# A change to a kernel

A Trainium2 kernel in raw Bass. Each change is traced through the code before it is run; then its result is given, and at the end why.

## The inputs

From the reference program:

~~~python
D_MODEL = 1024
BATCH = 1
SEQ = 256
DEPTH = 2
N_META = 16
MIX_WIDTH = D_MODEL
DIFF_WIDTH = MIX_WIDTH // 2
FOX_WIDTH = MIX_WIDTH - DIFF_WIDTH
DIFF_QK_DIM = 64
DIFF_V_DIM = 2 * DIFF_QK_DIM
DIFF_HEADS = DIFF_WIDTH // DIFF_V_DIM
FOX_HEAD_DIM = 64
FOX_HEADS = FOX_WIDTH // FOX_HEAD_DIM
ROPE_THETA = 10000.0
Q_BLOCK = 128
NORM_EPS = 1e-6
SPLITS = (DIFF_HEADS * 2 * DIFF_QK_DIM, DIFF_HEADS * 2 * DIFF_QK_DIM, DIFF_WIDTH, DIFF_WIDTH,
          FOX_WIDTH, FOX_WIDTH, FOX_WIDTH, FOX_WIDTH, FOX_HEADS)
PROJ_WIDTH = sum(SPLITS)
CHUNK = 64
D_POOL = D_MODEL // 4
POOL_WINDOWS = (2, 4, 8, 16)
N_POOL_GROUPS = len(POOL_WINDOWS)
POOL_GROUP = D_POOL // N_POOL_GROUPS
D_GMLP = 3 * D_MODEL // 8
GMLP_HEADS = 4
GMLP_HEAD_DIM = D_GMLP // GMLP_HEADS
GMLP_BLOCK = 128
D_CONV = D_MODEL - D_POOL - D_GMLP
CONV_WIDTH = 31
D_MIX = D_POOL + D_GMLP + D_CONV
D_IN = D_POOL + 2 * D_GMLP + 2 * D_CONV
D_FF = 2816
N_EXPERTS = 8
TOP_K = 2
D_FF_EXPERT = 3584
EPS = 1e-6
def setup_inputs(seed=0):
    out = dict(first_inputs(seed))
    for name, value in second_inputs(seed + 1).items():
        if name != "x":
            out[name + "_2"] = value
    return out
def setup_inputs(seed=0):
    import zlib
    import numpy as np
    out = dict(_drawn_inputs(seed))
    spreads = {}
    factors = {'subln_g': 2.887, 'conv_ln_b_2': 3.626, 'conv_pw_b_2': 2.805}
    for name, (base, spread) in spreads.items():
        noise = np.random.default_rng([zlib.crc32(name.encode()), seed]).standard_normal(out[name].shape)
        drawn = base * np.exp(spread * noise) if base else spread * noise
        out[name] = __import__('jax').numpy.asarray(drawn.astype(out[name].dtype))
    for name, factor in factors.items():
        out[name] = (out[name] * factor).astype(out[name].dtype)
    return out
~~~

## The kernel

This version passes the check below. Parts that the changes do not touch are left out, as marked.

~~~python
from contextlib import ExitStack
import numpy as np
import concourse.bass as bass
from concourse import mybir
F32 = mybir.dt.float32
F32R = mybir.dt.float32r
U32 = mybir.dt.uint32
I32 = mybir.dt.int32
ACT = mybir.ActivationFunctionType
ALU = mybir.AluOpType
AXX = mybir.AxisListType.X
P = 128
D = 1024
KD = D // P
META, SEQ = 16, 256
LEN = META + SEQ
LAYERS = 2
EPS = 1e-6
LAMBDA_INIT = [0.8 - 0.6 * float(np.exp(-0.3 * layer)) for layer in range(LAYERS)]
DIFF_HEADS, FOX_HEADS, HEAD = 4, 8, 64
FOX_AT = 32
FOX_K = FOX_AT + FOX_HEADS
# ... lines 23 to 66 left out
PROJ_U = 17
# ... lines 68 to 81 left out
TURNS = len(TURN_USES)
RAW, RING = 6, 3
POOL_T, GM_HEADS, GM_DIM, CONV_T, TAPS = 2, 4, 96, 3, 31
MIX_T = POOL_T + GM_HEADS + CONV_T
# ... lines 86 to 93 stand in the diff
XS_MIX = XS_FFN + KD
LEAD = 4
TOP_K = 2
FAR = 1000.0
REC = 4
SELECT_C, SLOT_C = 4, 2
# ... lines 100 to 107 stand in the diff
EXPERTS, CHUNKS, CHUNK = 8, 7, 512
UM = 6 * CHUNKS
UNIT_MIX = [LAYERS * U1, LAYERS * U1 + len(U2) + len(UF)]
UNIT_FF = UNIT_MIX[0] + len(U2)
UNIT_MOE = UNIT_MIX[1] + len(U2)
assert U1 % RAW == 0 and UM % RAW == 0 and RAW % RING == 0
POOL_WINDOWS = (2, 4, 8, 16)
PADC = TAPS - 1
PADP = max(POOL_WINDOWS)
MIX_NORM, FFN_NORM, MOE_NORM = (2, 4), 3, 5
MIX_SUM = (2, 3)
# ... lines 119 to 130 left out
EXPERT_UNITS = expert_units()
# ... lines 132 to 142 left out
def build_program(nc, io):
    ctx = ExitStack()
    with ctx:
# ... lines 146 to 153 left out
        bank = [ctx.enter_context(nc.psum_tensor(f"bank{i}", [P, 512], F32)) for i in range(8)]
# ... lines 155 to 157 left out
        uhi = sb("uhi", [P, KD, LEN], F32R)
        ulo = sb("ulo", [P, KD, LEN], F32R)
# ... lines 160 to 165 left out
        fin = sb("fin", [P, SEQ])
# ... lines 167 to 173 left out
        xT = zs[:, :, 0:SEQ]
        ident = sb("ident", [P, P])
        mean_d = sb("mean_d", [P, P])
        mean_h = sb("mean_h", [P, P])
        mean_c = sb("mean_c", [P, P])
        ones = sb("ones", [P, P])
        eps = sb("eps", [P, 1])
        one = sb("one", [P, 1])
        warm = sb("warm", [P, 8])
        gains = sb("gains", [P, 8, KD])
        first = ExitStack()
        hT = sb("hT", [P, KD, LEN], scope=first)
        early = ExitStack()
# ... lines 187 to 228 left out
        wsT = sb("wsT", [P, LAYERS, GM_HEADS, P], scope=second)
        gmb = sb("gmb", [P, LAYERS, GM_HEADS, SEQ], scope=second)
        gmg = sb("gmg", [P, LAYERS, GM_HEADS * GM_DIM], scope=second)
        poolw = sb("poolw", [P, LAYERS, POOL_T, 64], scope=second)
        pools = sb("pools", [P, LAYERS, POOL_T], scope=second)
# ... lines 234 to 251 left out
        py = sb("py", [P, POOL_T, SEQ], scope=mixer)
        gu = sb("gu", [P, GM_HEADS, SEQ], scope=mixer)
        gv = sb("gv", [P, 2, GM_HEADS * GM_DIM], scope=mixer)
        gss = sb("gss", [P, 4, 2], scope=mixer)
        gz = sb("gz", [P, GM_HEADS, SEQ], scope=mixer)
        gvj = gz[:].rearrange("p h t -> p (h t)")[:, 0:2 * GM_HEADS * GM_DIM].rearrange("p (a c) -> p a c", a=2)
        mhi = sb("mhi", [P, MIX_T, SEQ], F32R, scope=mixer)
        mlo = sb("mlo", [P, MIX_T, SEQ], F32R, scope=mixer)
# ... lines 260 to 267 left out
        before = ExitStack()
# ... lines 269 to 307 left out
        unit_done = sem("unit_done")
# ... lines 309 to 313 left out
        lam_landed, par2_landed, par3_landed = sem("lam_landed"), sem("par2_landed"), sem("par3_landed")
# ... lines 315 to 332 left out
        taken, cv_taken, sig_ready = sem("taken"), sem("cv_taken"), sem("sig_ready")
        gmix_step, gmix_ready, gbias_ready = sem("gmix_step"), sem("gmix_ready"), sem("gbias_ready")
        fsq_ready, fin_step, fin_done, fsd_ready, frs_ready, xg_ready = (sem(n) for n in ("fsq_ready", "fin_step", "fin_done", "fsd_ready", "frs_ready", "xg_ready"))
        vsq_ready, vsd_ready, vrs_ready, vn_ready = sem("vsq_ready"), sem("vsd_ready"), sem("vrs_ready"), sem("vn_ready")
        z_done, zb_ready, gm_ready = sem("z_done"), sem("zb_ready"), sem("gm_ready")
        scan_ready, pool_step, pool_ready, pool_done = sem("scan_ready"), sem("pool_step"), sem("pool_ready"), sem("pool_done")
# ... lines 339 to 342 left out
        mhi_ready, mlo_ready = sem("mhi_ready"), sem("mlo_ready")
# ... lines 344 to 368 left out
        def split_hi(act, n, turn=0, per=0, columns=None):
            c = columns or unit_columns(n)
            act.wait_ge(raw_landed[n % RAW], turn * (16 * (per // RAW)) + 16 * (n // RAW + 1))
            if n >= RING:
                act.wait_ge(unit_done, turn * per + (n - RING + 1))
            act.activation(whi[:, n % RING, 0:c], raw[:, n % RAW, 0:c], ACT.Copy).then_inc(hi_ready, 1)
        def split_lo(dve, n, turn=0, per=0, columns=None):
            c = columns or unit_columns(n)
            dve.wait_ge(hi_ready, turn * per + (n + 1))
            dve.tensor_tensor(wlo[:, n % RING, 0:c], raw[:, n % RAW, 0:c], whi[:, n % RING, 0:c].bitcast(F32),
                              ALU.subtract).then_inc(lo_ready, 1)
        def unit_views(n, k):
            c = unit_columns(n)
            return [t[:, n % RING, 0:c].rearrange("p (k c) -> p k c", k=k) for t in (whi, wlo)]
        def three_pass(pe, out, s_hi, s_lo, m_hi, m_lo, start, stop, shared=False):
            pe.matmul(out, s_hi, m_hi, start=start, stop=False, skip_group_check=shared)
            pe.matmul(out, s_hi, m_lo, start=False, stop=False, skip_group_check=shared)
            return pe.matmul(out, s_lo, m_hi, start=False, stop=stop, skip_group_check=shared)
# ... lines 387 to 399 left out
        def tile_done(l, i):
            u, half = proj_place(i)
            if half == U1_TILES[u] - 1:
                return unit_done, l * U1 + (u + 1)
# ... lines 404 to 409 left out
        def by_token(L):
            return slice(META, LEN) if L == 0 else slice(0, SEQ)
        def tap_sum(c, k):
            return bank[5 + c][:, (k % 2) * SEQ:(k % 2 + 1) * SEQ]
# ... lines 414 to 420 stand in the diff
        def _(sp):
            load_unit(sp, 0)
            sp.dma_start(gains[:], io["gains"]).then_inc(in_landed, 16)
            for i in range(2):
                ks = slice(i * KD // 2, (i + 1) * KD // 2)
                sp.dma_start(hT[:, ks, :], io["hT"][:, ks, :]).then_inc(x_landed[i], 16)
# ... lines 427 to 434 left out
            for l in range(LAYERS):
                for j in range(RAW, U1 + RAW):
                    c = unit_columns(j) if j < U1 else max(unit_columns(j), unit_columns(UNIT_MIX[0] + j - U1))
                    src = io["w"][bass.ds(l * U1 + j, 1), :, 0:c].rearrange("a p c -> (a p) c")
# ... lines 439 to 441 left out
            for first_n, count in ((UNIT_FF, FF_T), (UNIT_FF + FF_T, 2 * KD)):
# ... lines 443 to 445 left out
                with sp.Fori(0, (count - LEAD) // RAW) as t:
                    for j in range(RAW):
                        src = io["w"][bass.ds(t * RAW + (n + j), 1), :, 0:unit_columns(n + j)].rearrange("a p c -> (a p) c")
# ... lines 449 to 453 left out
            def expert(it):
                for j in range(2, UM + 2):
                    e = it % EXPERTS if j < UM else (it + 1) % EXPERTS
                    src = io["wm"][bass.ds(e, 1), j % UM].rearrange("a p c -> (a p) c")
# ... lines 458 to 475 left out
        def _(pe):
            def square_sum(q, first=0, tiles=TOKEN_TILES):
                pe.wait_ge(acc_step, q * (KD - 1) + (KD - 1))
                pe.matmul(bank[7][:, 0:LEN], mean_d[:], acc, start=True, stop=True)
                for i in range(tiles):
                    at = LEN + 2 * i
# ... lines 482 to 487 left out
            def project(l, i):
                u, s = proj_place(i)
                hi, lo = unit_views(u, KD)
# ... lines 491 to 577 left out
            def meet_values(l, p):
                if p < DIFF_HEADS:
                    o, c, w, part = p, 0, P, 0
                else:
                    f = p - DIFF_HEADS
                    o, c, w, part = DIFF_HEADS + f // 2, HEAD * (f % 2), HEAD, HEAD * (f % 2)
# ... lines 584 to 594 left out
                pe.matmul(b[:, 2 * P:LEN], v2[:, o % 2, c:c + w], pt[0:META, i, at2:at2 + META], start=False, stop=True,
                          skip_group_check=True).then_inc(pv_done, 1)
# ... lines 597 to 600 left out
            def out_views(d):
                hi, lo = unit_views(PROJ_U + max(d - 1, 0), KD)
                cols = slice(P, 2 * P) if d == 1 else slice(0, P)
                return hi[:, :, cols], lo[:, :, cols]
            def out_early(l, d):
                hi, lo = out_views(d)
# ... lines 607 to 617 left out
            def out_last(l, d):
                hi, lo = out_views(d)
# ... lines 620 to 623 left out
                if d:
                    mm.then_inc(unit_done, 1)
            def out_whole(l, d):
                hi, lo = out_views(d)
# ... lines 628 to 631 left out
                mm.then_inc(unit_done, 1)
# ... lines 633 to 657 left out
            def mixer_tiles(L):
                n0 = UNIT_MIX[L]
                items = [(c, half * P, P) for c in range(CONV_T) for half in range(2)]
# ... lines 661 to 667 stand in the diff
                    hi, lo = unit_views(n0 + u, KD)
                    pe.wait_ge(lo_ready, n0 + u + 1)
                    for i in (a, b):
                        if i in freed:
                            pe.wait_ge(taken, freed[i])
                    for k in range(KD):
                        if a == 0:
# ... lines 675 to 682 stand in the diff
                for c in range(CONV_T):
# ... lines 684 to 690 stand in the diff
                    hi, lo = unit_views(n, KD // 2)
# ... lines 692 to 699 stand in the diff
                    mm.then_inc(unit_done, 1)
                tiles(8, 9)
                tiles(10, 11)
                if L == 0:
                    pe.wait_ge(par2_landed, 16 * PAR2)
# ... lines 705 to 754 stand in the diff
                for k in range(CONV_T):
                    pe.wait_ge(clo_ready, CONV_T * L + k + 1)
                for f in range(CONV_T):
                    for k in range(CONV_T):
# ... lines 759 to 771 stand in the diff
            def ffn_in(f, t=0):
                n = UNIT_FF + f
                hi, lo = unit_views(n, KD)
# ... lines 775 to 778 left out
                for k in range(KD):
                    if f == 0:
                        pe.wait_ge(ulo_ready, FFN_NORM * KD + k + 1)
                    for half in range(2):
                        cols = slice(half * P, (half + 1) * P)
                        mm = three_pass(pe, bank[2 * half + f % 2][:, 0:SEQ], hi[:, k, cols], lo[:, k, cols],
                                        uhi[:, k, 0:SEQ], ulo[:, k, 0:SEQ], k == 0, k == KD - 1)
                mm.then_inc(unit_done, 1)
            def ffn_out(d):
                if d >= 2:
                    pe.wait_ge(xs_ready, XS_FFN + d - 2)
                for half in range(2):
                    n = UNIT_FF + FF_T + 2 * d + half
                    hi, lo = unit_views(n, FF_HALF)
# ... lines 793 to 799 left out
                    mm.then_inc(unit_done, 1)
# ... lines 801 to 914 left out
        def _(act):
# ... lines 916 to 941 left out
            def root(q):
                act.wait_ge(ms_done, q + 1)
                n = LEN + 2 * (TOKEN_TILES if q < LAYERS else 2)
                act.activation(sd[:, 0:n], bank[7][:, 0:n], ACT.Sqrt, bias=eps2[:] if q == LAYERS else eps[:]).then_inc(sd_ready, 1)
# ... lines 946 to 974 left out
            def exp_map(l, m):
# ... lines 976 to 981 left out
                for t, (q0, rows, c0, keys) in enumerate(QTILES):
                    op = act.activation(ex[0:rows, m % 4, c0:c0 + keys], sm[0:rows, m % 2, c0:c0 + keys], ACT.Exp,
                                        bias=nmax[0:rows, m % 4, t:t + 1], scale=-1.0, accum_out=sums[0:rows, m % 4, t:t + 1])
# ... lines 985 to 1022 left out
            act.activation(gmix[:, 2, :], gains[:, 2, :], ACT.Square).then_inc(gmix_step, 1)
            act.wait_ge(gmix_step, 1)
            act.activation(gmix[:, 1, :], gmix[:, 2, :], ACT.Sqrt, bias=eps[:]).then_inc(gmix_step, 1)
            for l in range(LAYERS):
# ... lines 1027 to 1031 left out
                for s in range(SLOTS):
# ... lines 1033 to 1037 left out
                    if s == ROOT_SLOT:
                        act.wait_ge(turn_taken, l * TURNS + (TURN_USES["sums", DIFF_HEADS - 1] + 1))
                        act.activation(msb[:], msb[:], ACT.Sqrt, bias=eps[:]).then_inc(subsd_ready, 1)
# ... lines 1041 to 1050 left out
                act.activation(warm[:, 1:2], eps[:], ACT.Sqrt)
                for u in range(PROJ_U, U1):
                    if u < U1 - 1:
                        split_hi(act, u + 3, l, U1, UNITC if u + 3 >= U1 else None)
                    for d in out_tiles(u):
                        act.wait_ge(x_ready, l * KD + (d + 1))
                        if l == LAYERS - 1 and d == 0:
                            act.wait_ge(gmix_step, 2)
                            act.wait_ge(gmix_ready, 1)
                        tile_hi(l + 1, d)
# ... lines 1061 to 1073 stand in the diff
                            act.wait_ge(par2_landed, 16 * PAR2)
                        if k > 3:
                            act.wait_ge(sum0_done, L * (TAPS - 1) + k - 3)
# ... lines 1077 to 1088 stand in the diff
                    act.wait_ge(taken, TAKES * L + 2 * c + 1)
                    act.activation(sig[:, c % 2, :], sig[:, c % 2, :], ACT.Sigmoid).then_inc(sig_ready, 1)
# ... lines 1091 to 1097 stand in the diff
                for tt in range(2):
                    op = act.activation(gvj[:, tt, :], bank[4 + tt][:, 0:GM_HEADS * GM_DIM], ACT.Square, accum_out=gss[:, 0, tt:tt + 1])
                op.then_inc(vsq_ready, 1)
                act.wait_ge(vsq_ready, L + 1)
                act.wait_ge(gbias_ready, L + 1)
                for tt in range(2):
                    op = act.activation(gss[:, 1, tt:tt + 1], gss[:, 0, tt:tt + 1], ACT.Sqrt, bias=gbias[:, 2 * tt:2 * tt + 1],
                                        scale=1.0 / (GM_HEADS * GM_DIM))
# ... lines 1106 to 1124 stand in the diff
                                   scale=convp[:, L, 1, c:c + 1]).then_inc(cs_ready, 1)
# ... lines 1126 to 1135 stand in the diff
                act.wait_ge(fa_ready, t * RAW + (f + 1))
                at = slice(f, f + 1) if isinstance(t, int) else bass.ds(t * RAW + f, 1)
                act.activation(fhi[:, at, :], fa[:, f % 2:f % 2 + 1, :], ACT.Copy).then_inc(fhi_ready, 1)
            def ffn_tile(d):
                q = MIX_NORM[1]
                act.wait_ge(xs_ready, XS_FFN + d + 1)
                act.activation(uhi[:, d, 0:SEQ], xT[:, d, :], ACT.Copy, scale=gains[:, GAIN_ROW[q], d:d + 1]).then_inc(uhi_ready, 1)
                if d >= 2:
                    act.wait_ge(acc_step, MIX_SUM[1] * (KD - 1) + max(d - 2, 1))
                act.activation(sq[:, d % 2, 0:SEQ], xT[:, d, :], ACT.Square).then_inc(sq_ready, 1)
            def ffn_unit(f, t=0):
                n = UNIT_FF + f
                split_hi(act, n + 2, t, RAW, UNITC)
                act.wait_ge(unit_done, t * RAW + (n + 1))
                if f >= 2:
                    act.wait_ge(fa_ready, t * RAW + (f - 1))
                act.activation(fs[:, f % 2, :], bank[f % 2][:, 0:SEQ], ACT.Silu).then_inc(fs_ready, 1)
                if f:
                    ffn_hi(f - 1, t)
            for L in range(LAYERS):
                mixer(L)
                norm_squares(MOE_NORM if L else FFN_NORM, SEQ, xT, xs_ready, 2, XS_MIX if L else KD)
                if L == 0:
# ... lines 1159 to 1163 left out
                            ffn_unit(LEAD + j, t)
                    ffn_hi(FF_T - 1)
                    for j in range(2 * KD):
                        split_hi(act, UNIT_FF + FF_T + j + 2)
# ... lines 1168 to 1174 stand in the diff
                if i % 2:
                    act.wait_ge(nt_ready, i + 1)
                    act.dma_start(tokens_dram[(i // 2) * P:(i // 2 + 1) * P, :], nt[:, i // 2, :]).then_inc(nt_stored, 16)
            act.wait_ge(tw_diff, 1)
            act.activation(tw[:, 1, :], tw[:, 0, :], ACT.Exp).then_inc(tw_exp, 1)
            for i in range(4):
                act.wait_ge(xt_done, 4)
                act.activation(xt[:, i // 2, (i % 2) * 512:(i % 2 + 1) * 512], bank[2 + i][:], ACT.Copy).then_inc(xt_ready, 1)
            def gathered_hi(half, g):
                act.wait_ge(gather_done, g * 2 + (half + 1))
                act.activation(hthi[:, 4 * half:4 * half + 4, :], bank[7][:].rearrange("p (k t) -> p k t", k=4), ACT.Copy).then_inc(hthi_ready, 1)
            def expert(it):
                def rows_hi(c):
                    act.wait_ge(at_done, it * CHUNKS + (c + 1))
                    act.activation(athi[:, c % 2], bank[4][:].rearrange("p (k t) -> p k t", k=4), ACT.Copy).then_inc(athi_ready, 1)
                w = warm[:, 7:8]
                act.activation(w, eps[:], ACT.Silu)
                for pos, (kind, c, part) in enumerate(EXPERT_UNITS):
# ... lines 1193 to 1197 left out
                    if kind == "gate":
                        act.wait_ge(unit_done, it * UM + (UNIT_MOE + pos + 1))
                        if c >= 2:
                            act.wait_ge(a_ready, it * CHUNKS + (c - 1))
                        act.activation(gs[:, c % 2, :], bank[c % 2][:], ACT.Silu).then_inc(silu_ready, 1)
# ... lines 1203 to 1223 left out
        def _(dve):
# ... lines 1225 to 1404 left out
            for l in range(LAYERS):
# ... lines 1406 to 1440 left out
                for u in range(PROJ_U, U1):
                    if u > PROJ_U:
                        split_lo(dve, u + 2, l, U1, UNITC if u + 2 >= U1 else None)
                    dve.wait_ge(unit_done, l * U1 + (u + 1))
                    for d in out_tiles(u):
                        dve.tensor_tensor(hT[:, d, :], hT[:, d, :], out_bank(d)[:, 0:LEN], ALU.add).then_inc(x_ready, 1)
# ... lines 1447 to 1452 left out
            def conv_taps(L, a, b):
                for i in range(a, min(b, len(taps))):
# ... lines 1455 to 1458 left out
                    count = L * len(taps) + i
# ... lines 1460 to 1464 left out
                    else:
                        dve.wait_ge(tap_done, count - 1)
                        op = dve.scalar_tensor_tensor(out, window, w, held, ALU.mult, ALU.add)
                    op.then_inc(tap_done, 1)
            def conv_sums(L):
                dve.wait_ge(tap_done, (L + 1) * len(taps))
                for c in range(1, CONV_T):
                    dve.tensor_tensor(cacc[:, c, :], cacc[:, c, :], tap_sum(c, 1), ALU.add).then_inc(conv_ready, 1)
            def mixer(L):
                n0 = UNIT_MIX[L]
                done = 0
                takes = TAKES * L
                scale = rstd[:, by_token(L)]
                def take(out, src):
# ... lines 1479 to 1492 stand in the diff
                        take(hpad[:, u, PADC:], bank[2 * u % 4][:, 0:SEQ])
                    if u == 1:
                        dve.wait_ge(par2_landed, 16 * PAR2)
                        dve.wait_ge(const2_ready, CONST2 * (L + 1))
                    if u == V_U + 2:
# ... lines 1498 to 1500 left out
                        for tt in range(2):
                            dve.scalar_tensor_tensor(gv[:, tt, :], bank[4 + tt][:, 0:GM_HEADS * GM_DIM], gss[:, 2, tt:tt + 1], gmg[:, L, :],
                                                     ALU.mult, ALU.mult).then_inc(vn_ready, 1)
                    if u == POOL_U + 1:
                        dve.wait_ge(unit_done, n0 + POOL_U + 1)
                        for c in range(POOL_T):
                            take(pa[:, c, :], bank[2 + c][:, 0:SEQ])
                        for c in range(POOL_T):
                            dve.wait_ge(taken, takes - POOL_T + c + 1)
                            dve.tensor_tensor_scan(pc[:, c, PADP:], one[:].to_broadcast([P, SEQ]), pa[:, c, :], 0.0,
                                                   ALU.mult, ALU.add).then_inc(scan_ready, 1)
                        if L == 0:
                            dve.wait_ge(fsd_ready, 1)
                            dve.reciprocal(fin[:], fin[:]).then_inc(frs_ready, 1)
                            dve.wait_ge(xg_ready, KD)
                            dve.wait_ge(frs_ready, 1)
                            for k in range(0, KD, 2):
                                pair = xT[:, k:k + 2, :]
# ... lines 1519 to 1526 stand in the diff
                        conv_taps(L, done, done + TAP_STEP)
                        done += TAP_STEP
                    if u == 2:
# ... lines 1530 to 1582 stand in the diff
                    split_lo(dve, n0 + LATE_U + 2 + b)
                    dve.wait_ge(out_done, 2 * L + b + 1)
                    for j in (2 * b, 2 * b + 1):
                        if j % 2:
                            dve.wait_ge(unit_done, n0 + LATE_U + b + 1)
                        tiles = xT[:, 2 * j:2 * j + 2, :]
                        dve.tensor_tensor(tiles, tiles, bank[j][:].rearrange("p (k t) -> p k t", k=2), ALU.add).then_inc(xs_ready, 1)
            def ffn_lo(f, t=0):
                dve.wait_ge(fhi_ready, t * RAW + (f + 1))
                at = slice(f, f + 1) if isinstance(t, int) else bass.ds(t * RAW + f, 1)
                dve.tensor_tensor(flo[:, at, :], fa[:, f % 2:f % 2 + 1, :], fhi[:, at, :].bitcast(F32), ALU.subtract).then_inc(flo_ready, 1)
            def ffn_unit(f, t=0):
                split_lo(dve, UNIT_FF + f + 2, t, RAW, UNITC)
# ... lines 1596 to 1601 left out
            def ffn_tile(d):
                q, base = MIX_NORM[1], MIX_SUM[1] * (KD - 1)
                dve.wait_ge(uhi_ready, q * KD + d + 1)
                dve.scalar_tensor_tensor(ulo[:, d, 0:SEQ], xT[:, d, :], gains[:, GAIN_ROW[q], d:d + 1], uhi[:, d, 0:SEQ].bitcast(F32),
                                         ALU.mult, ALU.subtract).then_inc(ulo_ready, 1)
# ... lines 1607 to 1611 left out
                dve.tensor_tensor(acc[:, 0:SEQ], acc[:, 0:SEQ] if d > 1 else sq[:, 0, 0:SEQ], sq[:, d % 2, 0:SEQ], ALU.add).then_inc(acc_step, 1)
            def ffn_add(d):
# ... lines 1614 to 1618 left out
                dve.wait_ge(unit_done, n + 2)
# ... lines 1620 to 1872 left out
def lay_out(a):
# ... lines 1874 to 1876 left out
    def put(n, part, at=0):
# ... lines 1878 to 1883 left out
    for l in range(LAYERS):
        w_in = np.pad(a["w_in"][l], ((0, 0), (0, fl + P - a["w_in"].shape[2])))
        for at in FOX_COPIES:
# ... lines 1887 to 1899 left out
        pool_w, gm_w, conv_w = POOL_T * P, GM_HEADS * GM_DIM, CONV_T * P
# ... lines 1901 to 1904 left out
        put(n + POOL_U, columns(win2, at_a, at_a + pool_w))
        for s in range(2):
            put(n + GU_U + s, columns(win2, at_u + s * gm_w // 2, at_u + (s + 1) * gm_w // 2))
            put(n + V_U + s, columns(win2[s * D // 2:(s + 1) * D // 2], at_v, at_v + gm_w))
        put(n + PW_U, columns(a["conv_pw_w_2"][l], 0, conv_w))
        rows = [(i * P, P) for i in range(POOL_T)] + [(pool_w + i * GM_DIM, GM_DIM) for i in range(GM_HEADS)]
        rows += [(pool_w + gm_w + i * P, P) for i in range(CONV_T)]
# ... lines 1912 to 1918 stand in the diff
    for i in range(2 * KD):
        d, h = divmod(i, 2)
        put(UNIT_FF + FF_T + i, columns(a["ffn_wd_2"][0][h * FF_HALF * P:(h + 1) * FF_HALF * P], d * P, (d + 1) * P))
    io["w"] = w
    wm = np.empty((EXPERTS, UM, P, UNITC), f32)
    for j, (kind, c, part) in enumerate(EXPERT_UNITS):
        if kind == "down":
            r0 = c * CHUNK + part * 2 * P
            block = a["moe_wd_2"][0][:, r0:r0 + 2 * P, :].reshape(EXPERTS, 2, P, D)
        else:
            m = a["moe_wg_2" if kind == "gate" else "moe_wu_2"][0]
            block = m[:, part * 512:(part + 1) * 512, c * CHUNK:(c + 1) * CHUNK].reshape(EXPERTS, 4, P, CHUNK)
# ... lines 1931 to 1934 left out
    gains = [a["norm_g"][0], a["norm_g"][1], a["final_g"], a["norm1_g_2"][0], a["norm2_g_2"][0], a["norm1_g_2"][1], a["norm2_g_2"][1], a["final_g_2"]]
# ... lines 1936 to 1946 left out
    for at in FOX_COPIES:
# ... lines 1948 to 1953 left out
    gmb = np.tile(a["gm_b_2"], (1, 1, SEQ // P))
# ... lines 1955 to 1974 left out
def declare(nc, arrays):
    io = {name.removeprefix("in_"): nc.dram_tensor(name, v.shape, F32, kind="ExternalInput").ap() for name, v in arrays.items()}
    io["out"] = nc.dram_tensor("out", (1, SEQ, D), F32, kind="ExternalOutput").ap()
# ... lines 1978 to 1985 left out
~~~

## The check

Each version is built for the chip and then run in the instruction-level simulator with its race detector on. The run must end, and the outputs must be finite and agree with the reference within bounds. A version can fail by a data race, a semaphore race, a deadlock, NaN or inf, wrong values, a read of memory that it has not written, or a refusal by the build. The simulator fills memory that was never written with NaN and refuses most reads of bytes that still belong to an earlier tile. The race detector takes semaphore waits and drains, with what follows from them, as order. Queue order serves between TensorE's matmuls and transposes, except in the row-tile case below; on another engine it does not order a compute instruction's write after an earlier compute instruction's read, whatever the distance. It also counts as data races, when nothing orders them, two engines on one PSUM bank and 32-partition quadrant, reads included; two matmuls from different row tiles of one tiling mode into one bank and quadrant; and two Pool instructions in which different Q7 cores both read or both write the same 16 partitions, the cores being counted from each operand's start partition. A wait on an engine's compute instruction covers its earlier compute instructions. Most reads of SBUF or PSUM bytes last written under another tensor's name are refused, padding included.

## Change 1, to the kernel above

~~~diff
--- before.py
+++ after.py
@@ -86,8 +86,9 @@
 MIX_SPLITS = POOL_T + GM_HEADS // 2 + CONV_T
 GM_CHUNK = 64
 TAKES = 2 * CONV_T + POOL_T + GM_HEADS
-POOL_TAP = 20
-TAP_STEP, PROD_STEP = 7, 4
+POOL_TAP = 18
+TAP_STEP = 7
+PRODUCTS_AT = (0, 0, 5, 10, 15, 19, 19, 25, TAPS)
 N_PAR, PAR2, PAR3, CONST2 = 5, 10, 2, 2
 MASK_TAP = 8
 XS_FFN = KD + KD // 2
@@ -100,8 +101,9 @@
 TRASH = TOP_K * SEQ
 GM_T = POOL_T + GM_HEADS
 U2 = [(KD, 256)] * 4 + [(KD // 2, GM_HEADS * GM_DIM)] * 2 + [(KD, 192)] * 2
-U2 += [(2 * GM_T, P)] * (KD // 2) + [(CONV_T, CONV_T * P)] + [(4 * CONV_T, P)] * 2
-POOL_U, V_U, GU_U, EARLY_U, PW_U, LATE_U = 3, 4, 6, 8, 12, 13
+U2 += [(2 * GM_T, P)] * (KD // 2 - 1) + [(CONV_T, CONV_T * P)] + [(2 * GM_T, P)] + [(4 * CONV_T, P)] * 2
+POOL_U, V_U, GU_U, EARLY_U, PW_U, LATE_U = 3, 4, 6, 8, 11, 13
+EARLY_UNITS = (EARLY_U, EARLY_U + 1, EARLY_U + 2, PW_U + 1)
 FF_T = 22
 FF_HALF = FF_T // 2
 UF = [(KD, 256)] * FF_T + [(FF_HALF, P)] * (2 * KD)
@@ -414,7 +416,9 @@
         def gate_out(pair):
             return bank[4 + pair]
         def pool_out(c):
-            return bank[3][:, c * SEQ:(c + 1) * SEQ]
+            return bank[2][:, c * SEQ:(c + 1) * SEQ]
+        def gated_out(h):
+            return bank[h // 2][0:GM_DIM, (h % 2) * SEQ:(h % 2 + 1) * SEQ]
         def pw_out(f):
             return bank[7 if f < 2 else 4][:, (f % 2) * SEQ:(f % 2 + 1) * SEQ]
         @block.sync
@@ -661,7 +665,7 @@
                 items += [(POOL_U, half * P, P) for half in range(2)]
                 items += [(GU_U + h // 2, GM_DIM * (h % 2), GM_DIM) for h in range(GM_HEADS)]
                 at = TAKES * L
-                freed = {4: at + 2, 5: at + 1, 6: at + 4, 7: at + 3, 8: at + 6, 9: at + 5, 10: at + 7, 11: at + 8}
+                freed = {4: at + 2, 5: at + 1, 6: at + 4, 7: at + 3, 8: at + 6, 10: at + 5}
                 tokens = by_token(L)
                 def tiles(a, b):
                     u = items[a][0]
@@ -675,8 +679,10 @@
                             pe.wait_ge(ulo_ready, MIX_NORM[L] * KD + k + 1)
                         for i in (a, b):
                             _, c0, w = items[i]
-                            mm = three_pass(pe, bank[i % 4][0:w, 0:SEQ], hi[:, k, c0:c0 + w], lo[:, k, c0:c0 + w],
-                                            uhi[:, k, tokens], ulo[:, k, tokens], k == 0, k == KD - 1)
+                            halves = w == GM_DIM
+                            out = gated_out(i - 2 * CONV_T - POOL_T) if halves else bank[i % 4][:, 0:SEQ]
+                            mm = three_pass(pe, out, hi[:, k, c0:c0 + w], lo[:, k, c0:c0 + w], uhi[:, k, tokens], ulo[:, k, tokens],
+                                            k == 0 and not (halves and i == b), k == KD - 1 and not (halves and i == a), shared=halves)
                         if a == 0 and k == SUM_AT:
                             square_sum(MIX_SUM[L], tokens.start, 2)
                     mm.then_inc(unit_done, 1)
@@ -684,7 +690,8 @@
                     tiles(2 * c, 2 * c + 1)
                     if L == 0 and c == 1:
                         pe.wait_ge(fin_step, KD - 1)
-                        pe.matmul(bank[4][:, 0:SEQ], mean_d[:], fin[:], start=True, stop=True).then_inc(fin_done, 1)
+                        pe.wait_ge(gbias_ready, 1)
+                        pe.matmul(bank[7][:, 0:SEQ], mean_d[:], fin[:], start=True, stop=True).then_inc(fin_done, 1)
                 tiles(6, 7)
                 for s in range(2):
                     n = n0 + V_U + s
@@ -692,8 +699,6 @@
                     pe.wait_ge(lo_ready, n + 1)
                     for tt in range(2):
                         out, t = bank[4 + tt][:, 0:GM_HEADS * GM_DIM], slice(tokens.start + tt * P, tokens.start + (tt + 1) * P)
-                        if L == 0 and s == 0 and tt == 0:
-                            pe.wait_ge(fsd_ready, 1)
                         for i in range(KD // 2):
                             k = s * (KD // 2) + i
                             mm = three_pass(pe, out, uhi[:, k, t], ulo[:, k, t], hi[:, i, :], lo[:, i, :], k == 0, k == KD - 1)
@@ -705,50 +710,66 @@
                     pe.wait_ge(par3_landed, 16 * PAR3)
                     pe.wait_ge(mask_ready, 1)
                 pe.wait_ge(vn_ready, 2 * (L + 1))
-                for h in range(GM_HEADS):
-                    b = gate_out(h // 2)
-                    for blk in range(2):
-                        c0 = (h % 2) * SEQ + blk * P
-                        mm = pe.matmul(b[0:GM_DIM, c0:c0 + P], gv[:, blk, h * GM_DIM:(h + 1) * GM_DIM], wsT[:, L, h, :], start=True, stop=True)
-                    if h % 2:
-                        mm.then_inc(z_done, 1)
+                for pair in range(2):
+                    b = gate_out(pair)
+                    pe.matmul(b[0:GM_DIM, :], ones[0:1, 0:GM_DIM], gmb[0:1, L, 2 * pair:2 * pair + 2, :].rearrange("p h t -> p (h t)"),
+                              start=True, stop=False, skip_group_check=True)
+                    for h in (2 * pair, 2 * pair + 1):
+                        for blk in range(2):
+                            c0 = (h % 2) * SEQ + blk * P
+                            mm = pe.matmul(b[0:GM_DIM, c0:c0 + P], gv[:, blk, h * GM_DIM:(h + 1) * GM_DIM], wsT[:, L, h, :],
+                                           start=False, stop=blk == 1 and h % 2 == 1, skip_group_check=True)
+                    mm.then_inc(z_done, 1)
             def mixer_parts(L):
                 pe.wait_ge(pool_ready, POOL_T * (L + 1))
-                pe.wait_ge(taken, TAKES * (L + 1))
                 for g in range(len(POOL_WINDOWS)):
                     part, c = slice(64 * (g % 2), 64 * (g % 2) + 64), g // 2
                     mm = pe.matmul(pool_out(c)[part, :], poolw[part, L, c, :], py[part, c, :], start=True, stop=True)
                 mm.then_inc(pool_done, 1)
-                def out_tile(n, d, first, count, place):
-                    hi, lo = unit_views(n, U2[n - UNIT_MIX[L]][0])
-                    for j in range(count):
-                        i = first + j
+                def out_tile(n, d, parts, first, place):
+                    count = U2[n - UNIT_MIX[L]][0]
+                    hi, lo = unit_views(n, count)
+                    per = GM_T if first == 0 else CONV_T
+                    for i in parts:
                         rows = slice(0, GM_DIM if POOL_T <= i < GM_T else P)
                         out = bank[d // 2][:, (d % 2) * SEQ:(d % 2 + 1) * SEQ]
-                        mm = three_pass(pe, out, hi[rows, place * count + j, :], lo[rows, place * count + j, :], mhi[rows, i, :], mlo[rows, i, :],
+                        at = place * per + i - first
+                        mm = three_pass(pe, out, hi[rows, at, :], lo[rows, at, :], mhi[rows, i, :], mlo[rows, i, :],
                                         i == 0 and d % 2 == 0, i == MIX_T - 1, shared=True)
                     return mm
-                def early_out(a):
-                    n = UNIT_MIX[L] + EARLY_U + a
+                pools_first, gates, lates = range(POOL_T), range(POOL_T, GM_T), range(GM_T, MIX_T)
+                def early_unit(a):
+                    n = UNIT_MIX[L] + EARLY_UNITS[a]
                     pe.wait_ge(lo_ready, n + 1)
-                    if a == 0:
-                        pe.wait_ge(mlo_ready, MIX_SPLITS * L + POOL_T + 2)
-                    for place in range(2):
-                        mm = out_tile(n, 2 * a + place, 0, GM_T, place)
-                    mm.then_inc(unit_done, 1)
-                early_out(0)
+                    return n
+                def early_tile(a, place):
+                    return out_tile(UNIT_MIX[L] + EARLY_UNITS[a], 2 * a + place, range(GM_T), 0, place)
+                n = early_unit(0)
+                pe.wait_ge(taken, TAKES * (L + 1))
+                pe.wait_ge(mlo_ready, MIX_SPLITS * L + POOL_T)
+                for place in range(2):
+                    out_tile(n, place, pools_first, 0, place)
+                pe.wait_ge(mlo_ready, MIX_SPLITS * L + POOL_T + 2)
+                for place in range(2):
+                    mm = out_tile(n, place, gates, 0, place)
+                mm.then_inc(unit_done, 1)
                 pe.wait_ge(sum0_done, (L + 1) * (TAPS - 1))
                 pe.wait_ge(conv_ready, (CONV_T - 1) * (L + 1))
                 for c in range(CONV_T):
                     mm = pe.matmul(bank[5][:, 0:SEQ], mean_c[:], cacc[:, c, :], start=(c == 0), stop=(c == CONV_T - 1))
                 mm.then_inc(mean_done, 1)
-                early_out(1)
+                early_unit(1)
+                early_tile(1, 0)
                 for c in range(CONV_T):
                     pe.wait_ge(csq_ready, CONV_T * L + c + 1)
                     mm = pe.matmul(bank[6][:, 0:SEQ], mean_c[:], csq[:, c, :], start=(c == 0), stop=(c == CONV_T - 1))
                 mm.then_inc(var_done, 1)
-                early_out(2)
-                early_out(3)
+                early_tile(1, 1).then_inc(unit_done, 1)
+                early_unit(2)
+                early_tile(2, 0)
+                early_tile(2, 1).then_inc(unit_done, 1)
+                early_unit(3)
+                early_tile(3, 0)
                 n = UNIT_MIX[L] + PW_U
                 hi, lo = unit_views(n, CONV_T)
                 pe.wait_ge(lo_ready, n + 1)
@@ -759,13 +780,14 @@
                         mm = three_pass(pe, pw_out(f), hi[:, k, f * P:(f + 1) * P], lo[:, k, f * P:(f + 1) * P],
                                         chi[:, k, :], clo[:, k, :], k == 0, k == CONV_T - 1)
                 mm.then_inc(unit_done, 1)
+                early_tile(3, 1).then_inc(unit_done, 1)
                 for b in range(2):
                     n = UNIT_MIX[L] + LATE_U + b
                     pe.wait_ge(lo_ready, n + 1)
                     if b == 0:
                         pe.wait_ge(mlo_ready, MIX_SPLITS * (L + 1))
                     for place in range(4):
-                        mm = out_tile(n, 4 * b + place, GM_T, CONV_T, place)
+                        mm = out_tile(n, 4 * b + place, lates, GM_T, place)
                         if place == 1:
                             mm.then_inc(out_done, 1)
                     mm.then_inc(unit_done, 1)
@@ -1061,13 +1083,10 @@
                         tile_square(l + 1, d)
                         if l == LAYERS - 1:
                             final_square(d)
-            for k in range(KD):
-                act.activation(xT[:, k, :], hT[:, k, META:LEN], ACT.Copy, scale=gains[:, 2, k:k + 1]).then_inc(xg_ready, 1)
-            root(2)
             def mixer(L):
                 n0 = UNIT_MIX[L]
-                def products(a):
-                    for k in range(a, min(a + PROD_STEP, TAPS)):
+                def products(u):
+                    for k in range(PRODUCTS_AT[u], PRODUCTS_AT[u + 1]):
                         if k == 0:
                             act.wait_ge(cv_taken, CONV_T * L + 1)
                             act.wait_ge(const2_ready, CONST2 * (L + 1))
@@ -1077,12 +1096,17 @@
                         out, bias = (prod[k % 3], 0.0) if k else (cacc[:, 0, :], convp[:, L, 0, 0:1])
                         act.activation(out, hpad[:, 0, k:k + SEQ], ACT.Identity, bias=bias, scale=convw[:, L, 0, k:k + 1]).then_inc(prod_ready, 1)
                 def unit(u):
-                    split_hi(act, n0 + u + 2)
                     if u:
-                        products((u - 1) * PROD_STEP)
+                        split_hi(act, n0 + u + 2)
+                        products(u)
                 def part(done_sem, count, out, src, func, **how):
                     act.wait_ge(done_sem, count)
                     act.activation(out, src, func, **how).then_inc(mhi_ready, 1)
+                split_hi(act, n0 + 2)
+                root(MIX_SUM[L])
+                if L == 0:
+                    for k in range(KD):
+                        act.activation(xT[:, k, :], hT[:, k, META:LEN], ACT.Copy, scale=gains[:, 2, k:k + 1]).then_inc(xg_ready, 1)
                 act.activation(warm[:, 6:7], eps[:], ACT.Sigmoid)
                 for c in range(CONV_T):
                     unit(c)
@@ -1091,7 +1115,7 @@
                 unit(POOL_U)
                 if L == 0:
                     act.wait_ge(fin_done, 1)
-                    act.activation(fin[:], bank[4][:, 0:SEQ], ACT.Sqrt, bias=eps[:]).then_inc(fsd_ready, 1)
+                    act.activation(fin[:], bank[7][:, 0:SEQ], ACT.Sqrt, bias=eps[:]).then_inc(fsd_ready, 1)
                 unit(V_U)
                 unit(V_U + 1)
                 act.wait_ge(unit_done, n0 + V_U + 2)
@@ -1106,19 +1130,20 @@
                 op.then_inc(vsd_ready, 1)
                 for u in (GU_U, GU_U + 1):
                     unit(u)
-                products((EARLY_U - 1) * PROD_STEP)
                 split_hi(act, n0 + EARLY_U + 2)
+                for c in range(POOL_T):
+                    part(pool_done, L + 1, mhi[:, c, :], pool_out(c), ACT.Copy, scale=pools[:, L, c:c + 1])
                 for pair in range(2):
                     hs = slice(2 * pair, 2 * pair + 2)
                     part(gm_ready, 2 * L + pair + 1, mhi[0:GM_DIM, POOL_T + 2 * pair:POOL_T + 2 * pair + 2, :], gz[0:GM_DIM, hs, :], ACT.Copy)
-                for c in range(POOL_T):
-                    part(pool_done, L + 1, mhi[:, c, :], pool_out(c), ACT.Copy, scale=pools[:, L, c:c + 1])
+                split_hi(act, n0 + PW_U)
                 for c in range(CONV_T):
                     act.wait_ge(centred, CONV_T * L + c + 1)
                     act.activation(csq[:, c, :], cacc[:, c, :], ACT.Square).then_inc(csq_ready, 1)
-                split_hi(act, n0 + EARLY_U + 3)
                 act.wait_ge(var_done, L + 1)
                 act.activation(crs[:, 0, :], bank[6][:, 0:SEQ], ACT.Sqrt, bias=eps[:]).then_inc(csd_ready, 1)
+                act.activation(warm[:, 5:6], eps[:], ACT.Silu)
+                split_hi(act, n0 + PW_U + 1)
                 for c in range(CONV_T):
                     act.wait_ge(cn_ready, CONV_T * L + c + 1)
                     act.activation(csq[:, c, :], cacc[:, c, :], ACT.Silu, bias=convp[:, L, 2, c:c + 1],
@@ -1126,10 +1151,10 @@
                 for c in range(CONV_T):
                     act.wait_ge(cs_ready, CONV_T * L + c + 1)
                     act.activation(chi[:, c, :], csq[:, c, :], ACT.Copy).then_inc(chi_ready, 1)
-                for n in range(n0 + PW_U, n0 + LATE_U + 2):
-                    split_hi(act, n)
+                split_hi(act, n0 + LATE_U)
                 for f in range(CONV_T):
                     part(unit_done, n0 + PW_U + 1, mhi[:, GM_T + f, :], pw_out(f), ACT.Identity, bias=convp[:, L, 3, f:f + 1])
+                split_hi(act, n0 + LATE_U + 1)
                 split_hi(act, n0 + LATE_U + 2)
                 split_hi(act, n0 + LATE_U + 3)
             def ffn_hi(f, t=0):
@@ -1168,7 +1193,6 @@
                         if j >= 3 and j % 2:
                             ffn_tile(j // 2 - 1)
                     ffn_tile(KD - 1)
-                    root(MIX_SUM[1])
             for i in range(4):
                 act.wait_ge(nt_done, i + 1)
                 act.activation(nt[:, i // 2, (i % 2) * 512:(i % 2 + 1) * 512], bank[2 + i][:], ACT.Copy).then_inc(nt_ready, 1)
@@ -1479,14 +1503,22 @@
                     nonlocal takes
                     takes += 1
                     dve.tensor_tensor(out, src, scale[0:out.shape[0], :], ALU.mult).then_inc(taken, 1)
+                def take_pair(pair):
+                    nonlocal takes
+                    takes += 2
+                    out, src = gu[0:GM_DIM, 2 * pair:2 * pair + 2, :], bank[pair][0:GM_DIM, :].rearrange("p (h t) -> p h t", h=2)
+                    by = scale[0:GM_DIM, :].unsqueeze(1).to_broadcast([GM_DIM, 2, SEQ])
+                    dve.tensor_tensor(out, src, by, ALU.mult).then_inc(taken, 2)
                 def gated(c):
                     dve.wait_ge(sig_ready, CONV_T * L + c + 1)
                     dve.wait_ge(taken, TAKES * L + 2 * c + 2)
                     dve.tensor_tensor(hpad[:, c, PADC:], hpad[:, c, PADC:], sig[:, c % 2, :], ALU.mult).then_inc(cv_taken, 1)
+                split_lo(dve, n0 + 2)
                 norm_scale(MIX_NORM[L])
                 dve.tensor_scalar(gbias[:], bank[7][:, LEN:LEN + 4], EPS, EPS * (EPS if L else EPS * EPS), ALU.mult, ALU.add).then_inc(gbias_ready, 1)
                 for u in range(8):
-                    split_lo(dve, n0 + u + 2)
+                    if u:
+                        split_lo(dve, n0 + u + 2)
                     if u < CONV_T:
                         dve.wait_ge(unit_done, n0 + u + 1)
                         take(sig[:, u % 2, :], bank[(2 * u + 1) % 4][:, 0:SEQ])
@@ -1519,8 +1551,7 @@
                                 dve.tensor_tensor(pair, pair, fin[:].unsqueeze(1).to_broadcast([P, 2, SEQ]), ALU.mult).then_inc(xs_ready, 2)
                     if u == GU_U + 1:
                         dve.wait_ge(unit_done, n0 + GU_U + 1)
-                        for h in range(2):
-                            take(gu[0:GM_DIM, h, :], bank[h][0:GM_DIM, 0:SEQ])
+                        take_pair(0)
                     if u < 2:
                         gated(u)
                     if u:
@@ -1530,53 +1561,46 @@
                         gated(u)
                     if u == GU_U + 1:
                         dve.wait_ge(unit_done, n0 + GU_U + 2)
-                        for h in range(2, GM_HEADS):
-                            take(gu[0:GM_DIM, h, :], bank[h][0:GM_DIM, 0:SEQ])
-                        if L == 0:
-                            dve.wait_ge(par3_landed, 16 * PAR3)
+                        take_pair(1)
                         for pair in range(2):
                             hs = slice(2 * pair, 2 * pair + 2)
                             z = gate_out(pair)[0:GM_DIM, :].rearrange("p (h t) -> p h t", h=2)
                             dve.wait_ge(z_done, 2 * L + pair + 1)
-                            dve.tensor_tensor(gz[0:GM_DIM, hs, :], z, gmb[0:GM_DIM, L, hs, :], ALU.add).then_inc(zb_ready, 1)
-                        dve.wait_ge(taken, takes)
-                        for pair in range(2):
-                            hs = slice(2 * pair, 2 * pair + 2)
-                            dve.wait_ge(zb_ready, 2 * L + pair + 1)
-                            dve.tensor_tensor(gz[0:GM_DIM, hs, :], gz[0:GM_DIM, hs, :], gu[0:GM_DIM, hs, :], ALU.mult).then_inc(gm_ready, 1)
-                split_lo(dve, n0 + EARLY_U + 2)
+                            dve.wait_ge(taken, takes - 2 + 2 * pair)
+                            dve.tensor_tensor(gz[0:GM_DIM, hs, :], z, gu[0:GM_DIM, hs, :], ALU.mult).then_inc(gm_ready, 1)
                 def hi_there(i):
                     dve.wait_ge(mhi_ready, MIX_SPLITS * L + i + 1)
+                hi_there(POOL_T - 1)
+                for c in range(POOL_T):
+                    dve.scalar_tensor_tensor(mlo[:, c, :], pool_out(c), pools[:, L, c:c + 1], mhi[:, c, :].bitcast(F32),
+                                             ALU.mult, ALU.subtract).then_inc(mlo_ready, 1)
                 for pair in range(2):
-                    hi_there(pair)
+                    hi_there(POOL_T + pair)
                     ms = slice(POOL_T + 2 * pair, POOL_T + 2 * pair + 2)
                     dve.tensor_tensor(mlo[0:GM_DIM, ms, :], gz[0:GM_DIM, 2 * pair:2 * pair + 2, :], mhi[0:GM_DIM, ms, :].bitcast(F32),
                                       ALU.subtract).then_inc(mlo_ready, 1)
-                hi_there(2 + POOL_T - 1)
-                for c in range(POOL_T):
-                    dve.scalar_tensor_tensor(mlo[:, c, :], pool_out(c), pools[:, L, c:c + 1], mhi[:, c, :].bitcast(F32),
-                                             ALU.mult, ALU.subtract).then_inc(mlo_ready, 1)
                 conv_taps(L, done, len(taps))
                 conv_sums(L)
+                split_lo(dve, n0 + EARLY_U + 2)
                 dve.wait_ge(mean_done, L + 1)
                 for c in range(CONV_T):
                     dve.tensor_tensor(cacc[:, c, :], cacc[:, c, :], bank[5][:, 0:SEQ], ALU.subtract).then_inc(centred, 1)
-                split_lo(dve, n0 + EARLY_U + 3)
+                split_lo(dve, n0 + PW_U)
                 dve.wait_ge(csd_ready, L + 1)
                 dve.reciprocal(crs[:, 1, :], crs[:, 0, :]).then_inc(crs_ready, 1)
                 dve.wait_ge(crs_ready, L + 1)
                 for c in range(CONV_T):
                     dve.tensor_tensor(cacc[:, c, :], cacc[:, c, :], crs[:, 1, :], ALU.mult).then_inc(cn_ready, 1)
+                split_lo(dve, n0 + PW_U + 1)
                 for c in range(CONV_T):
                     dve.wait_ge(chi_ready, CONV_T * L + c + 1)
                     dve.tensor_tensor(clo[:, c, :], csq[:, c, :], chi[:, c, :].bitcast(F32), ALU.subtract).then_inc(clo_ready, 1)
-                for n in range(n0 + PW_U, n0 + LATE_U + 2):
-                    split_lo(dve, n)
-                hi_there(POOL_T + 2 + 1)
+                split_lo(dve, n0 + LATE_U)
                 for f in range(CONV_T):
                     hi_there(POOL_T + 2 + f)
                     dve.scalar_tensor_tensor(mlo[:, GM_T + f, :], pw_out(f), convp[:, L, 3, f:f + 1],
                                              mhi[:, GM_T + f, :].bitcast(F32), ALU.add, ALU.subtract).then_inc(mlo_ready, 1)
+                split_lo(dve, n0 + LATE_U + 1)
                 if L == 0:
                     dve.wait_ge(xs_ready, KD)
                 for b in range(2):
@@ -1912,7 +1936,7 @@
         for dd in range(KD):
             for i, (r0, nr) in enumerate(rows):
                 early = i < GM_T
-                u, at = (EARLY_U + dd // 2, (dd % 2) * GM_T + i) if early else (LATE_U + dd // 4, (dd % 4) * CONV_T + i - GM_T)
+                u, at = (EARLY_UNITS[dd // 2], (dd % 2) * GM_T + i) if early else (LATE_U + dd // 4, (dd % 4) * CONV_T + i - GM_T)
                 put(n + u, wout2[r0:r0 + nr, dd * P:(dd + 1) * P], at * P)
     for f in range(FF_T):
         put(UNIT_FF + f, np.concatenate([columns(a[name][0], f * P, (f + 1) * P) for name in ("ffn_wg_2", "ffn_wu_2")], axis=2))
~~~

### Trace

1. The diff in order.
 - Constants: POOL_TAP 20→18, product schedule PRODUCTS_AT, U2 reordered (PW_U=11, last early unit 12).
 - Banks: pool_out moves to bank 2. gated_out packs two heads in bank 0 or 1.
 - PE tiles: `freed` and start/stop flags change. fin matmul goes to bank 7 behind gbias_ready, and the fsd_ready wait goes.
 - PE z: bias matmul from ones and gmb.
 - PE parts: `taken` wait moves, early units split around the statistics and PW.
 - ACT: root moves into mixer, xT copies after it, products by table, pool parts before gate parts, split_hi respread, a Silu warm.
 - DVE: first split_lo before norm_scale, take_pair, one multiply for gz, mlo order, split_lo respread.
 - Host: EARLY_UNITS in the layout.

2. Unit table. Indices are 0-3 (8,256), 4-5 V, 6-7 GU, 8-10 early, 11 PW with 3·384 columns, 12 early with 12·128, 13-14 late. EARLY_UNITS = (8,9,10,12). The host puts dd=6,7 into unit 12 at (dd%2)*6+i, and `at = place * per + i - first` gives the same. Late: place*3+i-6, also matching. The host puts PW at PW_U, so values land where they are read.

3. Products. `unit(u)` runs u=1..7: 0-4, 5-9, 10-14, 15-18, none, 19-24, 25-30. That is all 31. k=0 waits cv_taken 1, from gated(0), whose sigmoid precedes ACT's unit(1). The use of POOL_TAP is left out. If the adder stops for the scan near tap 18, ACT can still issue through about k=20. products(4) ends at 18, while DVE's scan at u=4 needs only split_hi(n0+6) and earlier work. No cycle shows.

4. Banks of the tiles. DVE takes item 1 at count 1, 0 at 2, 3 at 3, 2 at 4, 5 at 5, 4 at 6, pools at 7 and 8. Items 8 and 9 use bank 0, last held by item 4: `8: at + 6`. Items 10 and 11 use bank 1, last held by item 5: `10: at + 5`. Both fit.

5. Could packing two heads in a bank lose a partial sum? At k=0 head a has start=True and clears bank × quadrants 0-2 (96 partitions). Head b has no start, finds clear bits in columns 256-511 and overwrites. The Trainium skill's PSUM page gives this as a working idiom when only the first matmul issued carries first_mm. At k=1..7 both add. stop falls only on b at k=7.

6. take_pair(0) waits unit_done n0+7 and reads bank 0 while PE fills bank 1. Shapes are [96,2,256] for out, source and broadcast scale, with one PSUM input. `then_inc(taken, 2)` keeps the total at 6+2+4=12.

7. fin in bank 7. Earlier readers are root on ACT and gbias on DVE. PE waits `gbias_ready, 1`. The body of norm_scale is left out, but it consumes sd, which root writes. But tap_sum(2,·) is also bank 7: may DVE write it while ACT reads fin? In conv_taps, `wait_ge(tap_done, count - 1)` covers tap i-2, so the list runs channel by channel. Channel 2 starts at tap 31. At 7 per step (u=1: 0-6, u=3: 14-20, u=5: 28-34) that is u=5, and u=4 already holds `dve.wait_ge(fsd_ready, 1)`. Ordered. Bank 4 no longer holds fin, so the dropped V wait had nothing left to guard.

8. z with bias. The first matmul is K=1, 96×512 fp32, exactly one bank, start=True. Four matmuls then add into disjoint columns, start=False, so z+b results. Bank 4/5 readers are covered by `vn_ready`. gmb row 0 is covered by PE's `par3_landed` wait, which stands before it. K=1 sits at row 0 and is not of the 128-row mode, so two row tiles of one mode do not meet. The fill of `ones` is left out. DVE then multiplies z by gu, pair 0 after taken ≥ at+10, pair 1 after at+12, matching take_pair. The old (z+b)·u is kept.

9. pool_out in bank 2. Pool takes from bank 2 precede the scans and hence pool_ready. ACT reads both columns, DVE waits hi_there(1), that is mhi_ready ≥2, then reads. PE restarts bank 2 only at d=4, after mlo_ready. Bank 0 at d=0 comes after `taken` ≥12(L+1). The wait moved, and pool matmuls no longer need it since the gate heads left bank 2.

10. Split counts per layer: mhi pools 1-2, gates 3-4, conv 5-7. hi_there(2+pair) needs 3 and 4, hi_there(4+f) needs 5-7. PE waits mlo 2, then 4, then 7. Consistent.

11. Ring of three, by hand.
 - split_hi(11) needs unit 8, which needs only the four mlo writes already enabled.
 - split_hi(12) needs unit 9: early_tile(1,1) follows var_done, which ACT has already awaited.
 - split_hi(13) needs unit 10, 14 needs 11 (PW), 15 needs 12, 16 needs 13.
 - PE awaits lo of 12 before PW. DVE's split_lo(12) follows the cn multiplies, and ACT's split_hi(12) precedes its cn_ready waits.
 - clo for PW needs chi, with no PE event between.
 - DVE's split_lo(10) before mean_done needs a split_hi issued long before.
 - PW increments unit_done before tile 7 does, so n0+12 means PW and n0+13 means unit 12.
 No deadlock.

12. Out tiles' start flags. Bank 0: d=0,i=0 starts, then d=1 pools, then gates. Bank 3: d=6, PW in banks 7 and 4, then d=7; nothing restarts bank 3 in between. PW in bank 7 follows conv_ready, and mean in bank 5 follows the z reads through mlo_ready 4.

13. Root placement. ms_done for q=2 or 3 comes from PE tiles(0,1), needing lo of n0 only. split_hi(n0+2) waits unit_done n0, the previous phase's last unit. DVE's split_lo(n0+2) then precedes norm_scale with its hi already issued. No cycle.

14. xT copies now follow root(2), so DVE may pass sd_ready and write sig and hpad while ACT still reads hT. Do the mixer tensors overlay hT? hT sits in its own `first` scope, and the lines closing it are left out, so overlap cannot be shown. The xT readers themselves wait `xg_ready, KD`. If mixer buffers took hT's bytes, this would be a race.

15. The new Silu warm writes warm column 5 from eps on ACT, legal and unread in the printed lines.

16. Weighing: no printed line yields a fault. The riskiest new access is the fin result in bank 7 beside DVE's tap sums, closed by `dve.wait_ge(fsd_ready, 1)` ahead of tap 31. The remaining doubt is the delayed hT read against unseen scope placement, a possible data race. A pass is the forecast.

Verdict before the run: it passes the check (chance of passing: 76 in 100).

### Result

The version failed with a data race.

~~~text
PsumBankConflict: PSUM bank conflict (core 0): DVE READ(bank7) and the earlier Activation READ(bank7) both use PSUM bank 7, partitions 0-31, and nothing orders them: the earlier instruction is Activation instruction #451 and engine DVE is only synchronized with Activation instructions through #450.
Prior Instruction I-8889 : ACT Activation wait:S[unit_done]>=60 out=[dt.float32r@mhi_set+1792:[[2304, 128], [1, 256]]] in=[dt.float32@bank7_set+256:[[512, 128], [1, 256]], dt.float32@convp_set+10:[[24, 128], [1, 1]], 1, 0] func=ActivationFunctionType.Identity  update:S[mhi_ready]++1
Current Instruction I-11292 : DVE TensorScalarPtr wait:S[mhi_ready]>=5 out=[dt.float32r@mlo_set+1536:[[2304, 128], [1, 256]]] in=[dt.float32@bank7_set:[[512, 128], [1, 256]], dt.float32@convp_set+9:[[24, 128], [1, 1]], dt.float32@mhi_set+1536:[[2304, 128], [1, 256]]] op0=AluOpType.add reverse0=False op1=AluOpType.subtract reverse1=False apply_transpose=False is_tensor_scalar_addr=False is_scalar_tensor_tensor=True is_tensor_tensor_scan=False negate_second_output=False  update:S[mlo_ready]++1
~~~

## Trying a fix

ACT #451 reads bank 7 at column 256 for `mhi` tile 7, f=1. DVE reads bank 7 at column 0 for `mlo` tile 6, f=0. DVE's `mhi_ready>=5` is `hi_there(POOL_T + 2 + f)` at L=0, f=0: it covers ACT through #450 only. `pw_out` puts f=0 and f=1 in one bank, so f=0's operand is ready while ACT still reads that bank for f=1. The diff dropped `hi_there(POOL_T + 2 + 1)`, the wait for count 6 ahead of the loop. A repair can put both ACT reads of bank 7 before DVE's first. Restoring that wait does so and keeps the respread splits; f=2 lies alone in bank 4. The pool pair in bank 2 already has its wait, `hi_there(POOL_T - 1)`.

~~~diff
--- before.py
+++ after.py
@@ -1597,4 +1597,5 @@
                     dve.tensor_tensor(clo[:, c, :], csq[:, c, :], chi[:, c, :].bitcast(F32), ALU.subtract).then_inc(clo_ready, 1)
                 split_lo(dve, n0 + LATE_U)
+                hi_there(POOL_T + 2 + 1)
                 for f in range(CONV_T):
                     hi_there(POOL_T + 2 + f)
~~~

DVE now waits for `mhi_ready` 6 per layer, so ACT has finished with bank 7 before DVE reads it; ACT's f=2 read is in bank 4. ACT's f=1 part needs only the PW `unit_done`, which needs no `mlo` write from this loop, so no cycle arises. Counts do not change. The remaining risk is a second fault later in layer 0 or in layer 1, which this stop hid, such as around the moved root. Chance of passing: 86 in 100.

The patched version passed the check.

The pass confirms that the restored wait orders the reads in both layers; the patched version was not run on a chip. It cures the fault and gives up the overlap of DVE's f=0 part with ACT's f=1 part. Placing f=1 in `pw_out` in a bank that holds no other PW tile is another place to mend, untried; beside f=2 in bank 4 it would meet the same conflict. "needs only the PW `unit_done`" is false: ACT first passes `split_hi(act, n0 + LATE_U)`, which also waits for `raw_landed`. Its `unit_done` wait, for unit 10, is implied by the PW wait, but the load of that unit is in left-out lines, so the printed code alone does not show that no cycle arises; the run did end.

## Why change 1 failed

The rule that decides the case stands in the stated check and in the Trainium skill's PSUM page: two engines on one bank and quadrant collide, reads included, disjoint columns too. Before the change, `hi_there(POOL_T + 2 + 1)` ahead of the loop kept the two engines apart. That page measured ScalarE-read with VectorE-read raising the error on trn2 with wrong data, so a chip would be harmed if the reads overlap. This kernel on a chip: not run.

The trace in hindsight. Step 10 went wrong. It says "hi_there(4+f) needs 5-7" and closes with "Consistent": the waits were matched to each tile's own mhi value, as if that were all its reader needs, and the bank was never asked about. Step 9 had the right pattern at hand: for the pools it noted that ACT reads both columns and that DVE waits hi_there(1) first.

Step 1 listed the DVE hunk as mlo order and split_lo respread and left the deleted wait out. Step 12 named PW in banks 7 and 4 but looked only at PE's writes. Step 16's "no printed line yields a fault" is false, since the deleted wait and both PW readers are printed. It chose fin in bank 7 as the riskiest access; the reported conflict is in that bank, but between the PW readers. Step 14's doubt about hT is not borne out: the patched version leaves that order alone and passed.

To carry over. When a diff deletes or moves a semaphore wait, check the PSUM bank of each access behind it, not only its tile: any two accesses by different engines to one bank and quadrant, reads and disjoint columns included, need an order between them.
